# A change to a kernel

A Trainium2 kernel in Tile. Each change is traced through the code before it is run; then its result is given, and at the end why.

## The inputs

From the reference program:

~~~python
D_MODEL = 1024
BATCH = 1
SEQ = 256
DEPTH = 2
CTX_LEN = 256
GRID_W = 64
N_MIXERS = 2
FFN_DIM = 2816
N_FOURIER_GROUPS = 4
FOURIER_GROUP_DIM = D_MODEL // N_FOURIER_GROUPS
RET_HEADS = 4
RET_QK_DIM = D_MODEL // RET_HEADS
RET_V_DIM = 2 * D_MODEL // RET_HEADS
RET_QK_TOTAL = RET_HEADS * RET_QK_DIM
RET_V_TOTAL = RET_HEADS * RET_V_DIM
RET_IN_DIM = 2 * RET_QK_TOTAL + 2 * RET_V_TOTAL
RET_CHUNK = 128
ROPE_BASE = 10000.0
N_MOD = 9
NORM_EPS = 1e-6
N_FOURIER_LAYERS = (DEPTH + N_MIXERS - 1) // N_MIXERS
N_RET_LAYERS = DEPTH // N_MIXERS
kernel_name = "hybrid_fourier_retention_prefix_dit"
_drawn_inputs = setup_inputs
def setup_inputs(seed: int = 0) -> dict:
    key = jax.random.key(seed)
    ks = jax.random.split(key, 16)
    f32 = jnp.float32
    base_rate = -np.log(1.0 - 2.0 ** (-5.0 - np.arange(RET_HEADS, dtype=np.float32)))
    base_rate = jnp.asarray(base_rate, dtype=f32)
    return {
        "x": jax.random.normal(ks[0], (BATCH, SEQ, D_MODEL), f32),
        "c": jax.random.normal(ks[1], (BATCH, D_MODEL), f32),
        "ctx": jax.random.normal(ks[2], (BATCH, CTX_LEN, D_MODEL), f32),
        "c_ctx": jax.random.normal(ks[3], (D_MODEL,), f32),
        "ada_w": jax.random.normal(ks[4], (DEPTH, D_MODEL, N_MOD * D_MODEL), f32) * (0.5 * D_MODEL ** -0.5),
        "ada_b": jax.random.normal(ks[5], (DEPTH, N_MOD * D_MODEL), f32) * 0.01,
        "norm_g": 1.0 + 0.02 * jax.random.normal(ks[6], (DEPTH, 3, D_MODEL), f32),
        "final_g": 1.0 + 0.02 * jax.random.normal(ks[7], (D_MODEL,), f32),
        "ffn_w_gate": jax.random.normal(ks[8], (DEPTH, 2, D_MODEL, FFN_DIM), f32) * D_MODEL ** -0.5,
        "ffn_w_up": jax.random.normal(ks[9], (DEPTH, 2, D_MODEL, FFN_DIM), f32) * D_MODEL ** -0.5,
        "ffn_w_down": jax.random.normal(ks[10], (DEPTH, 2, FFN_DIM, D_MODEL), f32) * FFN_DIM ** -0.5,
        "four_w": jax.random.normal(ks[11], (N_FOURIER_LAYERS, D_MODEL, D_MODEL), f32) * D_MODEL ** -0.5,
        "four_b": jax.random.normal(ks[12], (N_FOURIER_LAYERS, D_MODEL), f32) * 0.01,
        "ret_w_in": jax.random.normal(ks[13], (N_RET_LAYERS, D_MODEL, RET_IN_DIM), f32) * D_MODEL ** -0.5,
        "ret_w_out": jax.random.normal(ks[14], (N_RET_LAYERS, RET_V_TOTAL, D_MODEL), f32) * RET_V_TOTAL ** -0.5,
        "ret_decay": base_rate * (1.0 + 0.05 * jax.random.normal(ks[15], (N_RET_LAYERS, 2, RET_HEADS), f32)),
    }
def setup_inputs(seed=0):
    import zlib
    import numpy as np
    out = dict(_drawn_inputs(seed))
    spreads = {}
    factors = {'ada_b': 3.777, 'norm_g': 5.184, 'final_g': 7.761, 'four_b': 40.283}
    for name, (base, spread) in spreads.items():
        noise = np.random.default_rng([zlib.crc32(name.encode()), seed]).standard_normal(out[name].shape)
        drawn = base * np.exp(spread * noise) if base else spread * noise
        out[name] = __import__('jax').numpy.asarray(drawn.astype(out[name].dtype))
    for name, factor in factors.items():
        out[name] = (out[name] * factor).astype(out[name].dtype)
    return out
~~~

## The kernel

This version passes the check below. Parts that the changes do not touch are left out, as marked.

~~~python
from contextlib import ExitStack, nullcontext
import numpy as np
import concourse.bass as bass
import concourse.tile as tile
from concourse import mybir
from concourse._compat import with_exitstack
from concourse.masks import make_identity
F32 = mybir.dt.float32
F32R = mybir.dt.float32r
AF = mybir.ActivationFunctionType
ALU = mybir.AluOpType
PSUM = bass.MemoryType.PSUM
P = 128
D = 1024
ND = D // P
S = 256
T2 = 2 * S
# ... lines 18 to 24 stand in the diff
NW = (6, 5, 5)
WT = 1024
EPS = 1e-6
GRID_W = 64
@with_exitstack
# ... lines 30 to 43 stand in the diff
    uid = [0]
    mark = [None] * 6
    def nm(s):
        uid[0] += 1
        return f"{s}_{uid[0]}"
    def ps_tile():
        return pspool.tile([P, 512], F32, tag="ps", name=nm("ps"))
    def aux_tile():
        return auxpool.tile([P, 512], F32, tag="aux", name=nm("aux"))
    def t_tile(dt=F32):
        return tpool.tile([P, 512], dt, tag="t", name=nm("t"))
    def x_tiles(d, s, n):
        return xctx[d // 4][:, d % 4 : d % 4 + n] if s else xlat[:, d : d + n]
    def x_tile(d, s):
        return x_tiles(d, s, 1)[:, 0]
    def q_tile(dt=F32):
# ... lines 60 to 67 stand in the diff
        nc.scalar.copy(hi, src)
        i = (lo_eng or nc.vector).tensor_tensor(lo, src, f32(hi), ALU.subtract)
        if lo_eng is None:
            mark[0] = i
    def load_raw(src, n):
        raw = rpool.tile([P, 2048], F32, tag="raw", name=nm("raw"))
        nc.sync.dma_start(raw[:, :n], src)
        return raw
    def wblock(src, n, other=None, lo_eng=None):
        raw = load_raw(src, n)
        if other is not None:
            two = load_raw(other, n)
            for i, op in enumerate((ALU.add, ALU.subtract)):
                u, v = (t.rearrange("p (g f c) -> p g f c", f=2, c=256)[:, :, i] for t in (raw, two))
                nc.gpsimd.tensor_tensor(u, u, v, op)
        pairs = []
        for o in range(0, n, WT):
            m = min(WT, n - o)
            hi = wpool.tile([P, WT], F32R, tag="wh", name=nm("wh"))
            lo = wpool.tile([P, WT], F32R, tag="wl", name=nm("wl"))
            split(hi[:, :m], lo[:, :m], raw[:, o : o + m], lo_eng)
            pairs.append((hi, lo))
        return pairs
    def wcols(blk, o, n):
        hi, lo = blk[o // WT]
        return hi[:, o % WT : o % WT + n], lo[:, o % WT : o % WT + n]
    def mm3(ps, lhs, rhs, start, stop):
        (lh, ll), (rh, rl) = lhs, rhs
        nc.tensor.matmul(ps, lh, rh, start=start, stop=False)
        nc.tensor.matmul(ps, lh, rl, start=False, stop=False)
        mark[4] = nc.tensor.matmul(ps, ll, rh, start=False, stop=stop)
# ... lines 99 to 101 left out
    xctx = [xpool.tile([P, ND // 2, S], F32, tag="x", name=nm("xctx")) for _ in range(2)]
# ... lines 103 to 107 left out
    nc.scalar.activation(cst[:, :, 0:2], cT, AF.Silu)
# ... lines 109 to 114 left out
    nc.vector.memset(meanw, 1.0 / D)
    epst = const.tile([P, 2], F32, name="epst")
    nc.vector.memset(epst[:, 0:1], EPS / D**2)
# ... lines 118 to 120 left out
    wide = const.tile([P, 2, D], F32, name="wide")
    mods = [const.tile([P, NMOD, ND, 2], F32, name=f"mods{l}") for l in range(DEPTH)]
    STREAMS = (slice(0, S), slice(S, T2))
    def scale_mods(l, m, d0, d1):
        dst = mods[l][:, m, d0:d1]
        if m % 3 == 1:
            g = normg[:, l, m // 3, d0:d1].unsqueeze(2).broadcast_to([P, d1 - d0, 2])
            nc.vector.scalar_tensor_tensor(dst, dst, 1.0, g, ALU.add, ALU.mult)
        elif m in (2, 8):
            nc.vector.tensor_scalar_mul(dst, dst, 0.5)
    FIRST = ((0, 2), (2, 4), (4, 8))
    def ada_load(piece, m):
# ... lines 133 to 139 stand in the diff
        return tiles
    def ada_first(piece, m, tiles):
        d0, d1 = FIRST[piece]
        n = 32 * (d1 - d0)
        ps = aux_tile()
        for k in range(ND):
# ... lines 146 to 151 left out
        t = q_tile()
        nc.vector.transpose(t[:, :n], ps[:, :n])
        tv = t[:, :n].rearrange("p (b c) -> p b c", c=32)
        bias = adab[:, 0, m, d0:d1].unsqueeze(2).broadcast_to([P, d1 - d0, 2])
        nc.vector.tensor_tensor(mods[0][:, m, d0:d1], tv[:, :, 0:2], bias, ALU.add)
# ... lines 157 to 159 left out
    def ada_load_next():
        if len(ahead) < len(queue):
            l, m, d = queue[len(ahead)]
            raw = rpool.tile([P, D], F32, tag="araw", bufs=2, name=nm("araw"))
            nc.gpsimd.dma_start(raw, a["ada_w"][l, m, d])
            ahead.append(raw)
    def ada_step():
        l, m, d = queue.pop(0)
        raw = ahead.pop(0)
        for v in range(2):
            dump = wpool.tile([P, D], mybir.dt.bfloat16, tag="dump", bufs=1, name=nm("dump"))
            nc.vector.tensor_tensor_reduce(
                dump, raw, wide[:, v, :], 1.0, adab[:, l, m, d : d + 1],
                ALU.mult, ALU.add, mods[l][:, m, d, v : v + 1],
# ... lines 174 to 178 left out
    def pump(n):
        credit[0] += n
        with tc.issue_after(mark[0].ins):
            while credit[0] >= 1.0:
                credit[0] -= 1.0
                if queue:
                    ada_step()
    def need(l, m):
        while queue and queue[0][:2] <= (l, m):
            ada_step()
    def keep_warm(n, after):
        with tc.issue_after(after.ins):
            ps = aux_tile()
            for _ in range(n):
                nc.tensor.matmul(ps[:, :P], meanw, meanw, start=True, stop=True)
    sums = {}
    def square_all(s):
        flat = lambda t: t.rearrange("p d f -> p (d f)")
        for d in range(0, ND, 2):
            sq = t_tile()
# ... lines 199 to 205 left out
        sums[s] = [n]
# ... lines 207 to 221 left out
    def rstd(s, r=None):
        if len(sums[s]) > 1:
            return rstd_soon(s)
        ps = aux_tile()
        mark[5] = nc.tensor.matmul(ps[:, :S], meanw, sums[s][0], start=True, stop=True)
        t = q_tile()
        mark[2] = nc.scalar.activation(t, ps[:, :S], AF.Sqrt, bias=epst[:, 1:2])
        if r is None:
            r = q_tile()
        mark[3] = nc.vector.reciprocal(r, t)
        return r
    def rstd_soon(s):
# ... lines 234 to 240 left out
        for t, ps in enumerate(pst):
            mark[2] = nc.scalar.activation(
                root[:, t : t + 1], ps[:, 0:1], AF.Sqrt, scale=1.0 / D**2, bias=epst[:, 0:1]
            )
        inv = spool.tile([P, 2], F32, tag="inv", name=nm("inv"))
        mark[3] = nc.vector.reciprocal(inv, root)
        diag = q_tile()
        nc.vector.tensor_tensor(
            diag.rearrange("p (a b) -> p a b", a=2), ident.unsqueeze(1).broadcast_to([P, 2, P]),
            inv.unsqueeze(2).broadcast_to([P, 2, P]), ALU.mult,
        )
        keep_warm(NW[1], mark[5])
# ... lines 253 to 255 left out
    def h_tiles():
        return [(h_tile(), h_tile()) for _ in range(ND)]
    def norm_mod(l, j, s, h, r):
        sl = STREAMS[s]
        done = []
        for d in range(ND):
            u = q_tile()
            sc, sh = mods[l][:, 3 * j + 1, d, s : s + 1], mods[l][:, 3 * j, d, s : s + 1]
            hi, lo = h[d][0][:, sl], h[d][1][:, sl]
            with tc.issue_after(done[d - 3].ins) if d > 2 else nullcontext():
                nc.vector.scalar_tensor_tensor(u, x_tile(d, s), sc, r, ALU.mult, ALU.mult)
            nc.scalar.activation(hi, u, AF.Identity, bias=sh)
            done.append(nc.vector.scalar_tensor_tensor(lo, u, sh, f32(hi), ALU.add, ALU.subtract))
        mark[0] = done[-1]
    def residual(d, ps, l, m, s):
        mark[0] = nc.vector.scalar_tensor_tensor(
            x_tile(d, s), ps, mods[l][:, m, d, s : s + 1], x_tile(d, s), ALU.mult, ALU.add
        )
    def product(ps, wblk, o, x, n, sl):
        for i in range(n):
            mm3(ps, wcols(wblk, o + i * 256, P), (x[i][0][:, sl], x[i][1][:, sl]), i == 0, i == n - 1)
    def project_last(l, m, load, x, n, both, after, each=None):
        def one(blk, d, s):
            ps = ps_tile()
            product(ps[:, :S], blk, (d % 2) * P, x, n, STREAMS[s])
# ... lines 281 to 291 left out
        for b in range(2):
            blk = load(b)
            for d in (2 * b, 2 * b + 1):
                ps = ps_tile()
                product(ps, blk, (d % 2) * P, x, n, slice(0, T2))
                for s in range(2):
                    residual(d, ps[:, STREAMS[s]], l, m, s)
                    square(d, s)
        blks = [load(2), load(3)]
        for s in range(2):
            for d in range(4, 8):
                one(blks[d // 2 - 2], d, s)
# ... lines 304 to 310 stand in the diff
            hid = []
            def hidden(psg, psu):
                sg = t_tile()
                mark[1] = nc.scalar.activation(sg[:, :width], psg[:, :width], AF.Silu)
                hf = t_tile()
                nc.vector.tensor_tensor(hf[:, :width], psu[:, :width], sg[:, :width], ALU.mult)
                uh, ul = a_tile(), a_tile()
                split(uh[:, :width], ul[:, :width], hf[:, :width])
                hid.append((uh, ul))
            def part(blk, ps, gu, kr, sl):
                for k in kr:
                    mm3(
# ... lines 323 to 329 stand in the diff
                pss = ps_tile(), ps_tile()
                for k in (range(4), range(4, ND)):
                    for gu in range(2):
                        part(blk, pss[gu], gu, k, slice(0, width))
                hidden(*pss)
                pump(RATE[f])
                i += 1
            n = c1 - c0
            if c0 == 0:
# ... lines 339 to 342 left out
            if c1 == NH:
                sqrt_table()
                project_last(l, 3 * j + 2, load, hid, n, width == T2, after, each)
            else:
                for b in range(4):
                    blk = load(b)
                    for d in (2 * b, 2 * b + 1):
                        ps = ps_tile()
                        product(ps[:, :width], blk, (d % 2) * P, hid, n, slice(0, width))
                        for s in range(width // S):
                            residual(d, ps[:, STREAMS[s]], l, 3 * j + 2, s)
                    pump(RATE[f])
            off += 4 * P * n * 256
    def wide_tails(slot):
        t = load_raw(a["four_t"][slot], D)
        wt = a_tile(), a_tile()
        for i, w in enumerate(wt):
            v = t[:, 512 * i : 512 * i + 512]
            nc.scalar.copy(w[:96], v[:96])
            u = t_tile(F32R)
            nc.scalar.copy(u[64:96], v[64:96])
            nc.gpsimd.tensor_tensor(w[64:96], v[64:96], f32(u[64:96]), ALU.subtract)
# ... lines 365 to 378 stand in the diff
        nc.vector.memset(nyq, 0.0)
# ... lines 380 to 386 stand in the diff
        def even_cols(s):
            return slice(s * EV, s * EV + EV)
        def odd_cols(s, g):
            o = g % 2 * S + s * P
            return slice(o, o + P)
        def stage1(s, g):
            ps = ps_tile()
# ... lines 394 to 399 left out
            f = t_tile()
            nc.scalar.copy(f[:, S:], pv[:, 1])
            nc.vector.tensor_tensor(f[:, :P], ps[:, :P], f[:, S : S + P], ALU.add)
            nc.vector.tensor_tensor(f[:, P:S], ps[:, P:S], f[:, S + P :], ALU.subtract)
            for tt in range(2):
                nc.vector.tensor_copy(nyq[:, s, tt, g::32], pv[:, tt, P : P + 1].broadcast_to([P, 3]))
            th, tl = t_tile(F32R), t_tile(F32R)
            split(th[:, :S], tl[:, :S], f[:, :S])
            e = edge[:, g % 2]
            split(e[0:1], e[32:33], f[0:1, S : S + P])
            return th, tl, e
        def stage2(s, g, ab):
            th, tl, e = ab
            ps = ps_tile()
            mm3(ps[:, :S], (th[:, :P], tl[:, :P]), dcols(512), True, False)
            nc.tensor.matmul(ps[:, :S], e[0:33], fix, start=False, stop=True)
            mm3(ps[:, S:], (th[:, P:S], tl[:, P:S]), dcols(768), True, True)
            yh, yl = even[g]
            split(yh[:, even_cols(s)], yl[:, even_cols(s)], ps[:, :EV])
            yh, yl = odd[g // 2]
            split(yh[:, odd_cols(s, g)], yl[:, odd_cols(s, g)], ps[:, S : S + P])
        def nyquist(s):
            ps = aux_tile()
            for tt in range(2):
                nc.tensor.matmul(
                    ps[:96, :EV], nyq[:, s, tt], tails[:, tt * S : tt * S + EV], start=(tt == 0), stop=(tt == 1)
                )
            t = t_tile(F32R)
            nc.scalar.copy(rows[:96, even_cols(s)], ps[:96, :EV])
            nc.scalar.copy(t[32:64, :EV], ps[32:64, :EV])
            nc.vector.tensor_tensor(rows[32:64, even_cols(s)], ps[32:64, :EV], f32(t[32:64, :EV]), ALU.subtract)
        wt = wide_tails(slot)
# ... lines 432 to 444 left out
        for b in range(4):
            blk = wblock(a["four_w"][slot, b, 0], 2048, a["four_w"][slot, b, 1])
            for d in (2 * b, 2 * b + 1):
# ... lines 448 to 462 left out
                nc.vector.tensor_tensor(zv[:, :, 0], ev[:, :, :P], ov, ALU.add)
                nc.vector.tensor_tensor(zv[:, :, 1], ev[:, :, :P], ov, ALU.subtract)
                nc.vector.tensor_copy(zv[:, :, 1, 0:1], ev[:, :, P : P + 1])
                for s in range(2):
                    residual(d, z[:, STREAMS[s]], l, 5, s)
                    square(d, s, nc.gpsimd if s else nc.vector, s == 0)
                    if d == ND - 1 and s == 0:
                        sqrt_table()
                        keep_warm(NW[0], mark[4])
                        after(0)
        after(1)
    def rsqrt_small(v, shape):
        I32 = mybir.dt.int32
        w = spool.tile(shape, F32, tag="rs_w", name=nm("rsw"))
        nc.vector.tensor_scalar_add(w, v, EPS)
        i = spool.tile(shape, I32, tag="rs_i", name=nm("rsi"))
        nc.vector.tensor_scalar(i, w.bitcast(I32), 1, None, ALU.logical_shift_right)
        y = spool.tile(shape, F32, tag="rs_y", name=nm("rsy"))
        nc.vector.tensor_scalar(y.bitcast(I32), i, -1.0, float(0x5F3759DF), ALU.mult, ALU.add)
        for _ in range(4):
            q = spool.tile(shape, F32, tag="rs_q", name=nm("rsq"))
            nc.vector.tensor_tensor(q, y, y, ALU.mult)
            q2 = spool.tile(shape, F32, tag="rs_q2", name=nm("rsq"))
            nc.vector.tensor_tensor(q2, q, w, ALU.mult)
            q3 = spool.tile(shape, F32, tag="rs_q3", name=nm("rsq"))
            nc.vector.tensor_scalar(q3, q2, -0.5, 1.5, ALU.mult, ALU.add)
            y2 = spool.tile(shape, F32, tag="rs_y", name=nm("rsy"))
            nc.vector.tensor_tensor(y2, y, q3, ALU.mult)
            y = y2
        return y
    def retention(l, slot, h, mid, after):
# ... lines 494 to 500 left out
        nc.vector.tensor_scalar(dneg, delta, -1.0, 0.0, ALU.mult, ALU.max)
        lg = const.tile([P, 2 * HEADS], F32, name="lg")
        nc.sync.dma_start(lg, a["decay"][slot].partition_broadcast(P))
        lgn = const.tile([P, 2 * HEADS], F32, name="lgn")
        nc.vector.tensor_scalar(lgn, lg, -1.0, None, ALU.mult)
        nc.vector.tensor_tensor(lgn, lgn, lg, ALU.min)
        lgp = const.tile([P, 2 * HEADS], F32, name="lgp")
        nc.vector.tensor_scalar(lgp, lgn, -1.0, None, ALU.mult)
        lg256 = const.tile([P, 2 * HEADS], F32, name="lg256")
        nc.vector.tensor_scalar(lg256, lgn, 256.0, None, ALU.mult)
        def rope(dst, tc_, ts_):
            nc.vector.tensor_tensor(dst[0], tc_[:, 0, :], ts_[:, 1, :], ALU.subtract)
            nc.vector.tensor_tensor(dst[1], tc_[:, 1, :], ts_[:, 0, :], ALU.add)
        cosb = cos.unsqueeze(1).broadcast_to([P, 2, S])
        sinb = sin.unsqueeze(1).broadcast_to([P, 2, S])
        v2 = lambda t: t.rearrange("p (a b) -> p a b", a=2)
        def masks(hd):
            f_, b_ = hd, HEADS + hd
            e1, e2 = t_tile(), t_tile()
            nc.scalar.activation(e1, dpos, AF.Exp, scale=lgn[:, f_ : f_ + 1])
            nc.scalar.activation(e2, dneg, AF.Exp, scale=lgn[:, b_ : b_ + 1])
# ... lines 522 to 533 stand in the diff
            blk = wblock(a["ret_in"][slot, hd, 0], 2048, lo_eng=lo_eng)
            ps = ps_tile()
            for dt in range(2):
                product(ps[:, dt * S : dt * S + S], blk, dt * P, h, ND, STREAMS[0])
            return ps
        def finish_q(ps):
            tcs, tsn, qf = t_tile(), t_tile(), t_tile()
            nc.vector.tensor_tensor(v2(tcs), v2(ps), cosb, ALU.mult)
            nc.vector.tensor_tensor(v2(tsn), v2(ps), sinb, ALU.mult)
            rope((qf[:, :S], qf[:, S:]), v2(tcs), v2(tsn))
            qh, ql = a_tile(), a_tile()
            split(qh, ql, qf)
            return qh, ql
        def project_k(hd, between=None):
            blk = wblock(a["ret_in"][slot, hd, 1], 2048)
            pk = [ps_tile(), ps_tile()]
# ... lines 550 to 553 left out
            else:
                for dt in range(2):
                    product(pk[dt], blk, dt * P, h, ND, slice(0, T2))
                    if dt == 0 and between is not None:
                        between()
            tcs, tsn = t_tile(), t_tile()
            for dt in range(2):
                nc.vector.tensor_tensor(tcs[:, dt * S : dt * S + S], pk[dt][:, :S], cos, ALU.mult)
                nc.vector.tensor_tensor(tsn[:, dt * S : dt * S + S], pk[dt][:, :S], sin, ALU.mult)
            kf = [t_tile(), t_tile()]
            rope((kf[0][:, :S], kf[1][:, :S]), v2(tcs), v2(tsn))
            kk = []
            for dt in range(2):
                nc.scalar.copy(kf[dt][:, S:], pk[dt][:, S:])
                th, tl = a_tile(), a_tile()
                split(th, tl, kf[dt])
                kk.append((th, tl))
            return kk
        def project_rows(blk, pss, half, x=h):
            for tt, ps in enumerate(pss):
# ... lines 574 to 580 left out
                    )
        def gates(pg):
            sgs = []
            for ps in pg:
                sg = a_tile(F32)
                mark[1] = nc.scalar.activation(sg, ps, AF.Silu)
# ... lines 587 to 593 stand in the diff
                w = 512 // len(parts[0])
                for i, tiles in enumerate(parts):
                    ps = ps_tile()
                    for dd in range(4):
                        o = dd * P
                        nc.tensor.matmul(
                            ps[:, o : o + P], h[4 * half + dd][i][:, j * P : j * P + P], identr, start=True, stop=True
                        )
                        turned[j, i, 4 * half + dd] = tiles[o // w][:, o % w : o % w + P]
                    for k, t in enumerate(tiles):
# ... lines 604 to 610 stand in the diff
            else:
                t = [xpool.tile([P, D], F32R, tag="x", name=nm("ht")) for _ in range(2)]
            return [[[t[i][:, o : o + 512]] for i in range(2)] for o in (0, 512)]
        def scores(q, kk, mask):
            pp = []
            for st in range(2):
                ps = ps_tile()
# ... lines 618 to 624 left out
                pf = t_tile()
                nc.vector.scalar_tensor_tensor(pf, ps, 1.0 / 16.0, mask[st], ALU.mult, ALU.mult)
                th, tl = a_tile(), a_tile()
                split(th, tl, pf)
                pp.append((th, tl))
            return pp
        def gather(pp):
            us = []
            for dp in range(4):
                ps = ps_tile()
                for dd in range(2):
                    d = 2 * dp + dd
                    for j in range(4):
                        o = j % 2 * S
                        hi, lo = (t[:, o : o + S] for t in pp[j // 2])
                        mm3(ps[:, dd * S : dd * S + S], (turned[j, 0, d], turned[j, 1, d]), (hi, lo), j == 0, j == 3)
                th, tl = a_tile(), a_tile()
                split(th, tl, ps)
                us += [(th[:, :S], tl[:, :S]), (th[:, S:], tl[:, S:])]
            return us
        def weighted(hd, us):
            mv = spool.tile([P, 2, 2], F32, tag="mv", name=nm("mv"))
            yn = [ps_tile() for _ in range(2)]
            for half in range(2):
                project_rows(wblock(a["ret_in"][slot, hd, 2 + half], 2048), yn, half, us)
            for it, ps in enumerate(yn):
                bst = spool.tile([P, 6], F32, tag="bst", name=nm("bst"))
                nc.vector.bn_stats(bst, ps)
                nc.vector.bn_aggr(mv[:, it, :], bst)
            if hd == HEADS - 1:
                sqrt_table()
                root = spool.tile([P, 2], F32, tag="root", name=nm("root"))
                mark[2] = nc.scalar.activation(root, mv[:, :, 1], AF.Sqrt, bias=epst[:, 1:2])
                rs = spool.tile([P, 2], F32, tag="inv", name=nm("inv"))
# ... lines 659 to 662 left out
            for it in range(2):
                t = t_tile()
                nc.vector.tensor_scalar(t, yn[it], mv[:, it, 0:1], rs[:, it : it + 1], ALU.subtract, ALU.mult)
                res.append(t)
            return res
        def gated(yn, sgs):
# ... lines 669 to 672 left out
            for cp in range(2):
# ... lines 674 to 679 left out
                th, tl = a_tile(), a_tile()
                split(th, tl, ps)
                zt += [(th[:, :S], tl[:, :S]), (th[:, S:], tl[:, S:])]
            return zt
        def project_out(hd, zt, between=None, behind=None):
            for half in range(2):
                blk = wblock(a["ret_out"][slot, hd, half], 2048)
                for dd in range(4):
                    d = 4 * half + dd
                    ps = ps_tile()
                    with tc.issue_after(behind) if half and behind is not None else nullcontext():
# ... lines 691 to 699 left out
        for hd in range(HEADS):
            if hd == 0:
                pq = [project_q(0, nc.gpsimd)]
                mid(0)
                pq.append(project_q(1, nc.gpsimd))
# ... lines 705 to 707 left out
                with tc.issue_after(mark[0].ins):
                    qs = {i: finish_q(ps) for i, ps in enumerate(pq)}
            elif hd > 1:
                qs[hd] = finish_q(project_q(hd))
            if hd == 0:
                with tc.issue_after(mark[0].ins):
# ... lines 714 to 716 left out
            pg = [ps_tile() for _ in range(2)]
            project_rows(wblock(a["ret_in"][slot, hd, 4], 2048), pg, 0)
# ... lines 719 to 723 left out
            project_rows(wblock(a["ret_in"][slot, hd, 5], 2048), pg, 1)
            sgs = gates(pg)
            us = gather(pp)
            if hd < HEADS - 1:
                with tc.issue_after(mark[0].ins):
                    mask = masks(hd + 1)
            yn = weighted(hd, us)
            def turn(yn=yn, sgs=sgs):
                zts.append(gated(yn, sgs))
            if hd == 0:
                kk = project_k(1, turn)
            else:
                project_out(hd - 1, zts.pop(0), turn, mark[4].ins)
        project_out(HEADS - 1, zts.pop(0))
# ... lines 738 to 754 stand in the diff
        n = 3
        early, late = slice(0, 1024), slice(1024, 2048)
        h = nxt["h"]
        r = []
        for s in range(2):
            square_all(s)
            r.append(rstd(s))
        banks = [(bank(), bank()) for _ in range(n)]
        with tc.issue_after(mark[2].ins), tc.issue_after(mark[3].ins):
# ... lines 764 to 767 left out
        for i in range(n):
            blks[i] += load(i, None, late)
        def modulated(q):
            for m in (1, 0):
                ada_first(q, m, ada[q, m])
            for d0 in range(*FIRST[q], 2):
                us = []
                for s in range(2):
                    u = t_tile().rearrange("p (d f) -> p d f", d=2)
                    nc.vector.tensor_tensor(u, x_tiles(d0, s, 2), r[s].unsqueeze(1).broadcast_to([P, 2, S]), ALU.mult)
                    us.append(u)
                for d in (d0, d0 + 1):
                    v = t_tile()
                    for s in range(2):
                        sc, sh = mods[0][:, 1, d, s : s + 1], mods[0][:, 0, d, s : s + 1]
                        if s:
                            nc.vector.tensor_scalar(v[:, STREAMS[s]], us[s][:, d - d0], sc, sh, ALU.mult, ALU.add)
                        else:
                            nc.scalar.activation(v[:, STREAMS[s]], us[s][:, d - d0], AF.Identity, scale=sc, bias=sh)
                    split(h[d][0], h[d][1], v)
        def parts(i, q0, q1):
            for gu in range(2):
                part(blks[i], banks[i][gu], gu, range(2 * q0, 2 * q1), slice(0, T2))
        modulated(0)
        parts(0, 0, 1)
        modulated(1)
        parts(0, 1, 2)
        parts(1, 0, 2)
        modulated(2)
        parts(2, 0, 2)
        for i in range(n):
            parts(i, 2, 4)
# ... lines 800 to 803 left out
        with tc.issue_after(nc.gpsimd.tensor_copy(done, mods[0][:, 0, ND - 1, 0:1]).ins):
            nc.gpsimd.dma_start(wide, a["c_row"].partition_broadcast(P))
            for _ in range(2):
                ada_load_next()
        with tc.issue_after(mark[1].ins):
            nc.scalar.activation(wide, wide, AF.Silu)
        return n, []
    def begin_two(load, bank, part, hidden):
        blks, banks = [load(0, nc.gpsimd)], [(bank(), bank()) for _ in range(2)]
        with tc.issue_after(mark[2].ins):
            blks.append(load(1, nc.gpsimd))
        lat, late = STREAMS
        for k in range(ND):
            for i, gu in ((0, 0), (0, 1), (1, 0)):
                part(blks[i], banks[i][gu], gu, (k,), lat)
            if k == 4:
                nxt["late"](0)
        part(blks[1], banks[1][1], 1, range(ND), lat)
        nxt["late"](1)
        with tc.issue_after(mark[0].ins), tc.issue_after(mark[2].ins):
            pre = [load(2)]
        for k in range(ND):
            for i in range(2):
                for gu in range(2):
                    part(blks[i], banks[i][gu], gu, (k,), late)
# ... lines 829 to 834 stand in the diff
            blks.append(load(1, nc.gpsimd))
        with tc.issue_after(mark[0].ins):
            pre = [load(2)]
        for k in range(ND):
            for i, gu in ((0, 0), (0, 1), (1, 0)):
                part(blks[i], banks[i][gu], gu, (k,), STREAMS[0])
# ... lines 841 to 843 left out
        return 2, pre
    def late(step):
        nxt["late"](step)
    scaled = []
    def scale_out(d):
        if d % 2 == 0:
            scaled.append(a_tile(F32).rearrange("p (a f) -> p a f", a=2))
        nc.scalar.mul(scaled[-1][:, d % 2], x_tile(d, 0), fing[:, d : d + 1])
    def finish(s):
        r = rstd(0)
        for i, t in enumerate(scaled):
            nc.vector.tensor_tensor(t, t, r.unsqueeze(1).broadcast_to([P, 2, S]), ALU.mult)
            dst = out[2 * P * i : 2 * P * (i + 1), :].rearrange("(a p) f -> p a f", p=P)
# ... lines 857 to 864 stand in the diff
def _order():
    n = np.arange(P)
    return np.concatenate([n, np.where(n, S - n, P)])
def _dft():
    n = np.arange(256, dtype=np.int64)
    ang = (2.0 * np.pi / 256.0) * ((n[:, None] * n[None, :]) % 256).astype(np.float64)
# ... lines 871 to 885 left out
def _layout(x, c, ctx, c_ctx, ada_w, ada_b, norm_g, final_g, ffn_w_gate, ffn_w_up, ffn_w_down,
# ... lines 887 to 889 left out
    xt = np.concatenate([x[0, order].T, ctx[0, order].T], 1)
# ... lines 891 to 893 left out
    o["ada_w"] = ada_w.reshape(DEPTH, D, NMOD, ND, P).transpose(0, 2, 3, 4, 1)
    w = ada_w[0, :, : 2 * D].reshape(ND, P, 2, ND, 4, 32)
    parts = []
    for m in range(2):
        for d0, d1, k in ((0, 2, 2), (2, 4, 2), (4, 8, 1)):
            v = w[:, :, m, d0:d1].reshape(ND // k, k, P, d1 - d0, 4, 32)
            parts.append(v.transpose(0, 2, 1, 4, 3, 5).ravel())
    o["ada_first"] = np.concatenate(parts)
# ... lines 902 to 904 left out
    gu = np.stack([ffn_w_gate, ffn_w_up], 2).reshape(2 * DEPTH, 2, 2, 4, P, NH, P)
    o["wgu"] = gu.transpose(0, 5, 4, 2, 1, 3, 6).reshape(2 * DEPTH, NH, P, 2048)
    wd = ffn_w_down.reshape(2 * DEPTH, NH, P, 4, 256)
    parts = [wd[:, c0:c1].transpose(0, 3, 2, 1, 4).reshape(2 * DEPTH, -1) for c0, c1 in CHUNKS]
    o["wd"] = np.concatenate(parts, 1)
    k = np.arange(P)
    first, second = np.zeros((2, 4, 2, P), np.int64)
    for g in range(4):
        first[g] = 256 * g + np.stack([k, 256 - np.maximum(k, 1)])
        second[g] = 256 * g + np.stack([256 - np.maximum(k, 1), np.where(k, k, 255)])
    pair = np.stack([four_w[:, first], four_w[:, second]], 1)
    pair[:, 1, :, 0, 0] = 0
    pair = pair.reshape(-1, 2, ND, P, 4, 256)
    o["four_w"] = pair.transpose(0, 4, 1, 3, 2, 5).reshape(-1, 4, 2, P, 2048)
    tails = np.zeros((four_w.shape[0], 4, 32, D), np.float32)
    tails[:, :3, :4] = four_w[:, None, 128::256]
    tails[:, :3, 4] = four_b[:, None]
    o["four_t"] = tails.reshape(-1, P, D)
# ... lines 923 to 930 left out
    o["dft"] = _dft()
    o["cos"], o["sin"] = _rope()
    i = j = order
    o["delta"] = (i[None, :] - j[:, None]).astype(np.float32).reshape(2, P, S).transpose(1, 0, 2).reshape(P, 512)
    return {k: np.ascontiguousarray(v) for k, v in o.items()}
def kernel(**inputs):
# ... lines 937 to 943 stand in the diff
    }
    out = nc.dram_tensor("out_0", (D, S), F32, kind="ExternalOutput").ap()
    with tile.TileContext(nc, schedule_with_timeline_sim=True) as tc:
        hybrid_block(tc, args, out)
    r = run_bass_kernel_spmd(nc, [{f"in_{k}": v for k, v in arrays.items()}], core_ids=[0])
    return np.ascontiguousarray(r.results[0]["out_0"].T[np.argsort(_order())])[None]
~~~

## The check

Each version is built for the chip and then run in the instruction-level simulator with its race detector on. The run must end, and the outputs must be finite and agree with the reference within bounds. A version can fail by a data race, a semaphore race, a deadlock, NaN or inf, wrong values, a read of memory that it has not written, or a refusal by the build. The simulator fills memory that was never written with NaN and refuses most reads of bytes that still belong to an earlier tile. Tile gives a tile its slot at its first write; tiles of one tag take their slots in the order in which the code first writes them, while other ready work may be reordered; a deadlock over slots is found when the kernel is built.

## Change 1, to the kernel above

~~~diff
--- before.py
+++ after.py
@@ -18,7 +18,7 @@
 DEPTH = 2
 FFN = 2816
 NH = FFN // P
-CHUNKS = ((0, 8), (8, 15), (15, 22))
+CHUNKS = ((0, 8), (8, 16), (16, 22))
 HEADS = 4
 NMOD = 9
 RATE = (2, 1.5, 1.5, 1.5)
@@ -30,14 +30,13 @@
 def hybrid_block(ctx: ExitStack, tc: tile.TileContext, a: dict, out: bass.AP):
     nc = tc.nc
     const = ctx.enter_context(tc.tile_pool(name="const", bufs=1))
-    hpool = ctx.enter_context(tc.tile_pool(name="hpool", bufs=16))
-    apool = ctx.enter_context(tc.tile_pool(name="apool", bufs=22))
-    tpool = ctx.enter_context(tc.tile_pool(name="tpool", bufs=6))
+    hpool = ctx.enter_context(tc.tile_pool(name="hpool", bufs=28))
+    apool = ctx.enter_context(tc.tile_pool(name="apool", bufs=18))
+    tpool = ctx.enter_context(tc.tile_pool(name="tpool", bufs=8))
     xpool = ctx.enter_context(tc.tile_pool(name="xpool", bufs=2))
     qpool = ctx.enter_context(tc.tile_pool(name="qpool", bufs=12))
-    mpool = ctx.enter_context(tc.tile_pool(name="mpool", bufs=2))
     rpool = ctx.enter_context(tc.tile_pool(name="rpool", bufs=3))
-    wpool = ctx.enter_context(tc.tile_pool(name="wpool", bufs=5))
+    wpool = ctx.enter_context(tc.tile_pool(name="wpool", bufs=4))
     spool = ctx.enter_context(tc.tile_pool(name="spool", bufs=4))
     pspool = ctx.enter_context(tc.tile_pool(name="pspool", bufs=6, space=PSUM))
     auxpool = ctx.enter_context(tc.tile_pool(name="auxpool", bufs=2, space=PSUM))
@@ -60,8 +59,8 @@
         return qpool.tile([P, S], dt, tag="q", name=nm("q"))
     def a_tile(dt=F32R):
         return apool.tile([P, 512], dt, tag="a", name=nm("a"))
-    def h_tile():
-        return hpool.tile([P, 512], F32R, tag="h", name=nm("h"))
+    def h_tile(dt=F32R):
+        return hpool.tile([P, 512], dt, tag="h", name=nm("h"))
     def f32(ap):
         return ap.bitcast(F32)
     def split(hi, lo, src, lo_eng=None):
@@ -133,7 +132,7 @@
         d0, d1 = FIRST[piece]
         tiles = []
         for i in range(2 * (d1 - d0)):
-            t = a_tile(F32)
+            t = (a_tile if piece else h_tile)(F32)
             o = (m * D + P * d0) * D + i * P * 512
             nc.sync.dma_start(t, a["ada_first"][o : o + P * 512].rearrange("(p f) -> p f", p=P))
             tiles.append(t)
@@ -304,7 +303,132 @@
                 if s == 1 and d == 4:
                     after(0)
         after(1)
+    def blocks_of_h():
+        return {b: [(h_tile(), h_tile()) for _ in range(2)] for b in ("B11", "B21", "T1", "T2", "T3", "B22", "T4")}
+    def norm_blocks(l, j, s, H, r, V):
+        last = []
+        def values(i):
+            v = a_tile(F32)
+            with tc.issue_after(last[-2].ins) if len(last) > 1 else nullcontext():
+                for o in range(2):
+                    d = 2 * i + o
+                    u = q_tile()
+                    sc, sh = mods[l][:, 3 * j + 1, d, s : s + 1], mods[l][:, 3 * j, d, s : s + 1]
+                    nc.vector.scalar_tensor_tensor(u, x_tile(d, s), sc, r, ALU.mult, ALU.mult)
+                    nc.scalar.activation(v[:, o * S : o * S + S], u, AF.Identity, bias=sh)
+            return v
+        def parts(b, i, v):
+            hi, lo = H[b][i]
+            nc.scalar.copy(hi, v)
+            last.append(nc.vector.tensor_tensor(lo, v, f32(hi), ALU.subtract))
+        if s == 0:
+            for i in range(4):
+                V[i] = values(i)
+                parts(("B11", "B21")[i // 2], i % 2, V[i])
+        else:
+            n1, n2, v12, v22 = [], [], [], []
+            for i in range(2):
+                v12.append(values(i))
+                n1.append(t_tile())
+                nc.vector.tensor_tensor(n1[i], V[i], v12[i], ALU.subtract)
+                parts("T1", i, n1[i])
+            for i in range(2):
+                v22.append(values(2 + i))
+                n2.append(t_tile())
+                nc.vector.scalar_tensor_tensor(n2[i], n1[i], -1.0, v22[i], ALU.mult, ALU.subtract)
+                parts("T2", i, n2[i])
+            for i in range(2):
+                t = t_tile()
+                nc.vector.tensor_tensor(t, v22[i], v12[i], ALU.subtract)
+                parts("T3", i, t)
+            for i in range(2):
+                parts("B22", i, v22[i])
+            for i in range(2):
+                t = t_tile()
+                nc.vector.scalar_tensor_tensor(t, n2[i], -1.0, V[2 + i], ALU.mult, ALU.subtract)
+                parts("T4", i, t)
+        mark[0] = last[-1]
+    def pair_weights(f, p):
+        x, y = (load_raw(a["wgu"][f, 2 * p + i], 2048) for i in range(2))
+        z = rpool.tile([P, WT], F32, tag="sum", bufs=1, name=nm("sum"))
+        at = {"A11": x[:, :WT], "A12": x[:, WT:], "A22": y[:, WT:], "S1": y[:, :WT], "S2": x[:, :WT], "S3": z, "S4": x[:, WT:]}
+        sums = [("S3", "A11", "S1"), ("S1", "S1", "A22"), ("S2", "A11", "S1"), ("S4", "A12", "S2")]
+        def block(b):
+            while any(s[0] == b for s in sums):
+                o, u, v = sums.pop(0)
+                nc.vector.tensor_tensor(at[o], at[u], at[v], ALU.add)
+            hi = wpool.tile([P, WT], F32R, tag="wh", name=nm("wh"))
+            lo = wpool.tile([P, WT], F32R, tag="wl", name=nm("wl"))
+            split(hi, lo, at[b])
+            return hi, lo
+        return block
+    def pair_steps(f, p, H, hid):
+        block = pair_weights(f, p)
+        al, be, ga = (ps_tile() for _ in range(3))
+        made, keep = {}, {}
+        def product(ps, w, b, first, ks=range(4)):
+            if 0 in ks:
+                made[w] = block(w)
+            wh, wl = made[w]
+            for k in ks:
+                hi, lo = (t[:, k % 2 * S : k % 2 * S + S] for t in H[b][k // 2])
+                for gu in range(2):
+                    o = gu * 512 + k * P
+                    for i, (u, v) in enumerate(((wh, hi), (wh, lo), (wl, hi))):
+                        mark[4] = nc.tensor.matmul(
+                            ps[:, gu * S : gu * S + S], u[:, o : o + P], v, start=(first and k + gu + i == 0),
+                            stop=(k == 3 and i == 2), skip_group_check=True,
+                        )
+        def kept(n, ps):
+            keep[n] = t_tile()
+            nc.scalar.copy(keep[n], ps)
+        def silu_mult(c, dst, sign=1.0):
+            g = q_tile()
+            mark[1] = nc.scalar.activation(g, c[:, :S], AF.Silu, scale=sign)
+            if sign < 0:
+                nc.vector.scalar_tensor_tensor(dst, c[:, S:], sign, g, ALU.mult, ALU.mult)
+            else:
+                nc.vector.tensor_tensor(dst, c[:, S:], g, ALU.mult)
+        def out(n):
+            uh, ul = a_tile(), a_tile()
+            split(uh, ul, keep[n])
+            hid.append((uh, ul))
+        def p1(ks=range(4)):
+            product(al, "A11", "B11", True, ks)
+            if 3 in ks:
+                kept("p1", al)
+        def p2(ks=range(4)):
+            product(be, "A12", "B21", True, ks)
+            if 3 in ks:
+                c = t_tile()
+                nc.vector.tensor_tensor(c, be, keep["p1"], ALU.add)
+                keep["h0"] = t_tile()
+                silu_mult(c, keep["h0"][:, :S])
+        def p5():
+            product(ga, "S1", "T1", True)
+            kept("p5", ga)
+        def p6():
+            product(al, "S2", "T2", False)
+            kept("u2", al)
+        def p7():
+            product(al, "S3", "T3", False)
+            c = t_tile()
+            nc.vector.scalar_tensor_tensor(c, al, -1.0, keep["p5"], ALU.mult, ALU.subtract)
+            keep["h1"] = t_tile()
+            silu_mult(c, keep["h1"][:, S:])
+        def p3():
+            product(ga, "S4", "B22", False)
+            c = t_tile()
+            nc.vector.tensor_tensor(c, ga, keep["u2"], ALU.add)
+            silu_mult(c, keep["h0"][:, S:])
+            out("h0")
+        def p4():
+            product(al, "A22", "T4", False)
+            silu_mult(al, keep["h1"][:, :S], -1.0)
+            out("h1")
+        return p1, p2, p5, p6, p7, p3, p4
     def half_ffn(l, j, h, width, begin, after, each=None):
+        paired = isinstance(h, dict)
         f = 2 * l + j // 2
         off = 0
         for c0, c1 in CHUNKS:
@@ -323,7 +447,10 @@
                         ps[:, sl], wcols(blk, k // 4 * 1024 + gu * 512 + k % 4 * P, P), (h[k][0][:, sl], h[k][1][:, sl]), k == 0, k == ND - 1,
                     )
             i, pre = c0, []
-            if c0 == 0:
+            if paired:
+                run_pairs(f, h, hid, c0 // 2, c1 // 2)
+                i = c1
+            elif c0 == 0:
                 i, pre = begin(lambda n, e=None, half=slice(0, 2048): wblock(a["wgu"][f, n][:, half], half.stop - half.start, lo_eng=e), ps_tile, part, hidden)
             while i < c1:
                 blk = pre.pop(0) if pre else wblock(a["wgu"][f, i], 2048)
@@ -365,14 +492,14 @@
         return wt
     def fourier(l, slot, h, mid, after):
         raw = load_raw(a["dft"][:, :1280], 1280)
-        dft = [(a_tile(), a_tile()) for _ in range(2)]
+        dft = [(h_tile(), h_tile()) for _ in range(2)]
         for i, (hi, lo) in enumerate(dft):
             split(hi, lo, raw[:, 512 * i : 512 * i + 512], nc.gpsimd)
         fix = a_tile()[0:33, :S]
         nc.scalar.copy(fix, raw[0:33, 1024:1280])
         def dcols(o):
             return tuple(t[:, o % 512 : o % 512 + S] for t in dft[o // 512])
-        tails = mpool.tile([P, 512], F32, tag="mk", name="tails")
+        tails = h_tile(F32)
         nc.sync.dma_start(tails, a["dft"][:, 1280:1792])
         halves = lambda t: t.rearrange("p (a b) -> p a b", a=2)
         nyq = a_tile(F32)[:, :384].rearrange("p (s t c) -> p s t c", s=2, t=2)
@@ -380,7 +507,7 @@
         nc.vector.memset(nyq[0:1, :, 0, 4::32], 16.0)
         edge = halves(a_tile()[:64, :S])
         nc.scalar.mul(edge, ident[:64].unsqueeze(1).broadcast_to([64, 2, P]), 0.0)
-        even = [(a_tile(), a_tile()) for _ in range(4)]
+        even = [(a_tile(), h_tile()) for _ in range(4)]
         odd = [(a_tile(), a_tile()) for _ in range(2)]
         rows = a_tile()
         EV = P + 1
@@ -522,12 +649,12 @@
             m1, m2 = t_tile(), t_tile()
             nc.vector.scalar_tensor_tensor(m1, delta, 0.0, e1, ALU.is_ge, ALU.mult)
             nc.vector.scalar_tensor_tensor(m2, delta, 0.0, e2, ALU.is_le, ALU.mult)
-            own = mpool.tile([P, 512], F32, tag="mk", name=nm("mk"))
+            own = h_tile(F32)
             nc.vector.tensor_tensor(own, m1, m2, ALU.add)
             e1, e2 = t_tile(), t_tile()
             nc.scalar.activation(e1, delta, AF.Exp, scale=lgn[:, f_ : f_ + 1], bias=lg256[:, f_ : f_ + 1])
             nc.scalar.activation(e2, delta, AF.Exp, scale=lgp[:, b_ : b_ + 1], bias=lg256[:, b_ : b_ + 1])
-            pre = mpool.tile([P, 512], F32, tag="mk", name=nm("mk"))
+            pre = h_tile(F32)
             nc.vector.tensor_tensor(pre, e1, e2, ALU.add)
             return own, pre
         def project_q(hd, lo_eng=None):
@@ -587,7 +714,7 @@
                 sgs.append(sg)
             return sgs
         turned = {}
-        identr = a_tile()[:, :P]
+        identr = h_tile()[:, :P]
         nc.scalar.copy(identr, ident)
         def turn_tokens(j, halves):
             for half, parts in enumerate(halves):
@@ -604,7 +731,7 @@
                         nc.scalar.copy(t, ps[:, k * w : k * w + w])
         def room(j):
             if j % 2:
-                make = (a_tile, lambda: q_tile(F32R))[j // 2]
+                make = (h_tile, lambda: q_tile(F32R))[j // 2]
                 return [[[make() for _ in range(1 + j // 2)] for _ in range(2)] for _ in range(2)]
             if j == 0:
                 t = [rpool.tile([P, D], F32R, tag="araw", bufs=2, name=nm("ht")) for _ in range(2)]
@@ -738,17 +865,19 @@
         keep_warm(NW[0], mark[4])
         after(0)
     nxt = {}
-    def prepare(l, j, width):
+    def prepare(l, j, width, paired=False):
         def after(s):
             if s == 0:
                 need(l, 3 * j + 1)
-                nxt["h"] = h = h_tiles()
-                norm_mod(l, j, 0, h, rstd(0))
+                nxt["h"] = h = blocks_of_h() if paired else h_tiles()
+                V = {}
+                norm = (lambda s, r: norm_blocks(l, j, s, h, r, V)) if paired else (lambda s, r: norm_mod(l, j, s, h, r))
+                norm(0, rstd(0))
                 def late(step):
                     if step == 0:
                         nxt["r"] = rstd(1)
                     else:
-                        norm_mod(l, j, 1, h, nxt["r"])
+                        norm(1, nxt["r"])
                 nxt["late"] = late
         return after
     def begin_first(load, bank, part, hidden):
@@ -829,6 +958,30 @@
         for i in range(2):
             hidden(*banks[i])
         return 2, pre
+    def run_pairs(f, H, hid, p0, p1):
+        if p0 == 0:
+            two = [pair_steps(f, p, H, hid) for p in range(2)]
+            for n in range(2):
+                for ks in ((0, 1), (2, 3)):
+                    for steps in two:
+                        steps[n](ks)
+                if n == 0:
+                    nxt["late"](0)
+            nxt["late"](1)
+            for n in range(2, 7):
+                for steps in two:
+                    steps[n]()
+                if n == 4:
+                    pump(RATE[f])
+            pump(RATE[f])
+            p0 = 2
+        for p in range(p0, p1):
+            s1, s2, s5, s6, s7, s3, s4 = pair_steps(f, p, H, hid)
+            for n, step in enumerate((s1, s2, s6, s5, s7, s3, s4)):
+                step()
+                if n == 4:
+                    pump(RATE[f])
+            pump(RATE[f])
     def begin_narrow(load, bank, part, hidden):
         blks, banks = [load(0, nc.gpsimd)], [(bank(), bank()) for _ in range(2)]
         with tc.issue_after(mark[2].ins):
@@ -857,8 +1010,8 @@
             (nc.scalar if i % 2 else nc.sync).dma_start(dst, t)
     nxt["h"] = h_tiles()
     half_ffn(0, 0, nxt["h"], T2, begin_first, prepare(0, 1, T2))
-    fourier(0, 0, nxt["h"], late, prepare(0, 2, T2))
-    half_ffn(0, 2, nxt["h"], T2, begin_two, prepare(1, 0, T2))
+    fourier(0, 0, nxt["h"], late, prepare(0, 2, T2, True))
+    half_ffn(0, 2, nxt["h"], T2, begin_two, prepare(1, 0, T2, True))
     half_ffn(1, 0, nxt["h"], T2, begin_two, prepare(1, 1, T2))
     retention(1, 0, nxt["h"], late, prepare(1, 2, S))
     half_ffn(1, 2, nxt["h"], S, begin_narrow, finish, scale_out)
@@ -937,7 +1090,7 @@
     import concourse.bacc as bacc
     from concourse.bass_utils import run_bass_kernel_spmd
     arrays = _layout(**{k: np.asarray(v) for k, v in inputs.items()})
-    nc = bacc.Bacc("TRN2", target_bir_lowering=False, num_devices=1)
+    nc = bacc.Bacc("TRN2", target_bir_lowering=False, num_devices=1, dynamic_dma_scratch_size=4096)
     args = {
         k: nc.dram_tensor(f"in_{k}", v.shape, mybir.dt.from_np(v.dtype), kind="ExternalInput").ap()
         for k, v in arrays.items()
~~~

### Trace

1. The hunks, in order.
 - `CHUNKS` becomes (0,8),(8,16),(16,22).
 - Pools: `hpool` 16→28, `apool` 22→18, `tpool` 6→8, `wpool` 5→4, `mpool` removed.
 - `h_tile` takes a dtype; `ada_load` piece 0 uses tag "h".
 - New: `blocks_of_h`, `norm_blocks`, `pair_weights` (tag "raw", new tag "sum" with `bufs=1`), and `pair_steps` (three "ps" banks per pair, tags "t", "q", "wh", "wl", "a").
 - `half_ffn` calls `run_pairs` when `h` is a dict.
 - `fourier`: `dft`, `tails` and the low half of `even` move to tag "h".
 - `retention`: masks, `identr` and `room(1)` move to tag "h".
 - `prepare` gains `paired`; `run_pairs` is new; two calls pass `True`.
 - The DMA scratch is set to 4096.

2. SBUF space, per partition. Before: h 16·2048=32768, a 22·2048=45056, t 12288, mk 4096, wh+wl 5·8192=40960; sum 135168. After: h 57344, a 36864, t 16384, wh+wl 32768, "sum" 4096; sum 147456. Growth is 12288 bytes. The Trainium skill's SBUF page gives 16 KiB of descriptor scratch per partition, so lowering it to 4096 frees 12288. The two match exactly, provided the argument counts bytes per partition.

3. Tag "h" in `fourier`: 16 for `h`, 4 `dft`, 1 `tails`, 4 `even` lows, 25 of 28. `blocks_of_h` makes 7·2·2=28 tiles, of which B11 and B21 (8) are written in `after(0)`, when the 16 old ones have been read by stage 1. Tag "a" there: fix, nyq, edge, 4 even, 4 odd, rows and 2 of wt make 14, plus four of `V` makes 18 of 18. It fits.

4. `ada_load`: pieces 1 and 2 take 8+16=24 "a" tiles with 18 slots, against 32 with 22 before. Piece 0 takes 8 "h" tiles, beside 16 of `h`, so 24 of 28. The pieces are consumed in order, and piece 1 frees 8 slots before the rest of piece 2 is needed. Only 6 loads wait, where 10 did.

5. Is the algebra right? Code: S1=A21+A22, S2=A11+S1, S3=A11+A21, S4=A12+S2. T1=B11−B12, T2=B12−B11−B22, T3=B22−B12, T4=B22−B12+B11−B21. Negating the second weight row gives Winograd's form: P5 and P6 carry two negations each, and P4 changes sign. So `al` after p4 is −C21, undone by `scale=sign` and `sign`; `c = -al - p5` is C22; `ga + u2` is C12; `be + p1` is C11. The signs hold. The column offset `gu * 512 + k * P` inside a 1024 half matches the `wgu` layout (half, gate/up, 4, P).

6. PSUM accumulation. `start=(first and k + gu + i == 0)` is set once per bank. The PSUM page says this clears the bits of the whole bank, so the `gu=1` columns overwrite and later matmuls add. `p6` and `p7` add onto `al` without a start, as intended. Two pairs take 6 banks of 6.

7. Buffers of the interleaved pairs. `two = [pair_steps(f, p, H, hid) for p in range(2)]` runs `pair_weights` twice before any product, so the loads in code order are x0, y0, x1, y1. Tag "raw" has `rpool` `bufs=3`. Tag "sum" has one slot, for z0 and then z1.

8. When does x0 go free? `at` puts A11 and S2 in `x[:, :WT]`, A12 and S4 in `x[:, WT:]`. The last reader of x0 is the `split` of S4 in pair 0's `p3`, at n=5. y0 lasts to A22 in `p4`, n=6. So y1, the fourth "raw" tile, has no slot before pair 0's `p3`; x1 holds the third slot until pair 1's own `p3`.

9. Who first needs y1? Pair 1's `p5`, at n=2: `block("S1")` pops `("S3", "A11", "S1")`, which reads y1 and writes z1, and then `("S1", "S1", "A22")`. n=0 and n=1 use only A11 and A12 of x0 and x1, so they run.

10. Can pair 0 simply go on ahead to `p3` while pair 1 stands? Each `block` takes a "wh" and a "wl" tile and `split` writes them. Code order from n=2 is S1(pair 0), S1(pair 1), S2(pair 0), S2(pair 1), S3(pair 0), S3(pair 1), S4(pair 0). First writes within one tag keep that order. S1(pair 1)'s `nc.scalar.copy(hi, src)` reads `y[:, :WT]`, so it waits for y1; S2(pair 0) and S4(pair 0) may not write "wh" before it. The "t" tag gives the same order: `kept("p5", ga)` of pair 1 precedes `kept("u2", al)` of pair 0.

11. This closes a cycle: S1(pair 1) needs y1's DMA; that DMA needs x0's or y0's slot; x0's release needs S4(pair 0); S4(pair 0)'s "wh" tile follows S1(pair 1)'s. Freedom to reorder other ready work does not break it, since the blocked tiles are ordered by tag.

12. Does the "sum" slot repeat it? z0 is written at pair 0's S1 and last read by the split of S3 in pair 0's `p7`, n=4. z1 is first written by pair 1's S1 step at n=2, and S1 must follow it because S3 reads `y[:, :WT]` before S1 overwrites it. S3(pair 0)'s "wh" tile again comes after S1(pair 1)'s. So even a fourth "raw" slot would leave a second, independent cycle.

13. Could `late(1)` or another user free a slot? Its tiles are "t", "q", "a" and "h"; it releases no "raw" or "sum" tile. Earlier weight loads have long been consumed by then. Nothing outside the two pairs holds the needed slots.

14. Order in `hid`, if it ran: at n=5 both pairs append "h0", at n=6 both append "h1", giving chunks 0, 2, 1, 3. `product` pairs `x[i]` with down-weight block `i`, and `wd[:, c0:c1]` is laid out in ascending order. Chunks 1 and 2 would meet each other's weights. Lines 339 to 342 are left out, so they are not judged.

15. Weighing. The slot cycle of steps 7 to 12 stands on every schedule and appears when the slots are assigned, before any value is computed; the order fault of step 14 would be met only afterwards. The forecast is a deadlock found during the build, at the first paired feed-forward half (layer 0, j=2).

Verdict before the run: it deadlocks (chance of passing: 3 in 100).

### Result

The version deadlocked.

~~~text
DeadlockException: Deadlock detected!
Tile araw_948_4569 (needed by I-4570, InstDMACopy from kernel.py::163) is waiting for a slot of tag 'araw' of pool 'rpool' (bufs=2); all of that tag's slots are held by araw_562_2863, araw_565_2869.
Tile raw_880_4167 (needed by I-4168, InstDMACopy from kernel.py::73) is waiting for a slot of tag 'raw' of pool 'rpool' (bufs=3); all of that tag's slots are held by raw_873_4157, raw_874_4159, raw_879_4165.
If the tiles on a line above must be live at the same time, raise bufs= for their tag or give some of them another tag.
  line 1099, in kernel: with tile.TileContext(nc, schedule_with_timeline_sim=True) as tc:
~~~

## Trying a fix

Steps 7 to 11 found it: `raw_880` is y1, and its three holders `raw_873`, `raw_874` and `raw_879` are x0, y0 and x1. The `araw` line likely follows from the stalled work. A repair can let pair 0 finish before pair 1's S1, which also mends the orders of steps 12 and 14.

~~~diff
--- before.py
+++ after.py
@@ -969,10 +969,8 @@
                     nxt["late"](0)
             nxt["late"](1)
-            for n in range(2, 7):
-                for steps in two:
+            for steps in two:
+                for n in range(2, 7):
                     steps[n]()
-                if n == 4:
-                    pump(RATE[f])
-            pump(RATE[f])
+                pump(RATE[f])
             p0 = 2
         for p in range(p0, p1):
~~~

Pair 0's S4 and A22 now take their "wh" and "wl" tiles before pair 1's S1, so x0 frees the slot for y1, and z0 is done before z1. `hid` becomes 0, 1, 2, 3. The "t" tiles peak near seven of eight with pair 1's h0 held, and the pump count stays two. Risks are the exact SBUF total, the tight "a" tag and values never yet computed; passing is still likelier than not. Chance of passing: 77 in 100.

The patched version passed the check.

The run confirms that the four loads fit three slots once pair 0's remaining steps precede pair 1's, and that the SBUF total and the values hold; it was not run on a chip. The patch cures the fault. It gives up the interleaving from n=2 on and moves the first of the two pumps; p1 and p2 still alternate. The later pairs already run singly. The run does not test the "sum" or `hid` order alone. The try counts the "t" tiles too high: in pair 0's remaining steps at most five must be live at once, `h0` of both pairs, `u2`, `c`, and first `p5`, then `h1`, since `p1` is last read in `p2`.

## Why change 1 failed

By Tile's rule, tiles of one tag are first written in code order. So a work item that waits for a slot in one tag must not stand, in another tag, ahead of the steps that free that slot.

The original kernel never held two pairs: `wblock` held one load, or two with `other`, so three slots sufficed.

`product` reads `hid` by position, so its entries must stand in chunk order. `out` appends in the order in which the code calls it, and in these loops only pairs whose `p3` and `p4` stand one pair after the other keep that order.

On a chip. The build stops while the instructions are being ordered, so no program exists and nothing reaches a chip.

The trace in hindsight. Steps 7 to 11 decided it, and the message confirms them: three holders and the fourth load waiting.

The build reached slot assignment, and the patched version, with the same pools and a scratch of 4096, passed, so the pools fit with that scratch; that alone does not show in what unit the argument of step 2 counts. The "sum" cycle of step 12 follows from the code but was not run with a fourth "raw" slot. The patched version keeps the one-slot tile and passes, since pair 0 is done with it first.

The order fault of step 14 (0, 2, 1, 3) is real in the code, but the failing version never reached it; the patched loop appends 0, 1, 2, 3. Step 4 rests partly on left-out lines, since the calls of `ada_load` are not printed.

To carry over. When two work items that each hold several tiles of one tag are interleaved, count the tiles live before the first release. Then check whether that release needs a tile of another tag queued behind the blocked item.
